# A change to a kernel

A Trainium2 kernel in Tile for eight cores. Each change is traced through the code before it is run; then its result is given, and at the end why.

## The inputs

From the reference program:

~~~python
D_MODEL = 1024
BATCH = 1
SEQ = 1024
DEPTH = 1
GRID_W = 64
CTX_LEN = 256
EPS = 1e-6
N_MOD = 6
D_RNN = 1024
RG_BLOCKS = 8
RG_BLOCK = D_RNN // RG_BLOCKS
CONV_W = 4
CONV_PAD_L = 2
RG_C = 8.0
MLA_HEADS = 8
QK_NOPE = 64
QK_ROPE = 32
V_HEAD = 64
Q_LORA = 256
KV_LORA = 128
ROPE_BASE = 10000.0
ATTN_SCALE = (QK_NOPE + QK_ROPE) ** -0.5
Q_BLOCK = 128
N_BRANCH = 2
N_EXPERTS = 16
CAPACITY_FACTOR = 2
D_EXPERT = 1024
SPLIT_POINTS = (D_RNN, 2 * D_RNN, 2 * D_RNN + Q_LORA, 2 * D_RNN + Q_LORA + KV_LORA, 2 * D_RNN + Q_LORA + KV_LORA + QK_ROPE)
D_IN = 2 * D_RNN + Q_LORA + KV_LORA + QK_ROPE + N_BRANCH * D_MODEL
kernel_name = "hybrid_rglru_mla_ecmoe_diffusion_layer"
~~~

The reference program's inputs, by name, type and shape, before any split over the cores:

~~~text
x: bfloat16 [1, 1024, 1024]
c: bfloat16 [1, 1024]
ctx: bfloat16 [1, 256, 1024]
c_ctx: bfloat16 [1024]
w_ada: bfloat16 [1, 1024, 6144]
b_ada: bfloat16 [1, 6144]
g_norm1: bfloat16 [1, 1024]
g_norm2: bfloat16 [1, 1024]
w_in: bfloat16 [1, 1024, 4512]
conv_w: bfloat16 [1, 4, 1024]
conv_b: bfloat16 [1, 1024]
rg_wa: bfloat16 [1, 2, 8, 128, 128]
rg_ba: bfloat16 [1, 2, 1024]
rg_wx: bfloat16 [1, 2, 8, 128, 128]
rg_bx: bfloat16 [1, 2, 1024]
rg_lambda: bfloat16 [1, 2, 1024]
w_rnn_out: bfloat16 [1, 1024, 1024]
g_q_lora: bfloat16 [1, 256]
w_uq: bfloat16 [1, 256, 768]
g_kv_lora: bfloat16 [1, 128]
w_uk: bfloat16 [1, 128, 512]
w_uv: bfloat16 [1, 128, 512]
g_q_nope: bfloat16 [1, 64]
g_q_rope: bfloat16 [1, 32]
g_k_nope: bfloat16 [1, 64]
g_k_rope: bfloat16 [1, 32]
w_mla_out: bfloat16 [1, 512, 1024]
w_o: bfloat16 [1, 1024, 1024]
w_router: bfloat16 [1, 1024, 16]
w_e_gate: bfloat16 [1, 16, 1024, 1024]
w_e_up: bfloat16 [1, 16, 1024, 1024]
w_e_down: bfloat16 [1, 16, 1024, 1024]
~~~

## The kernel

This version passes the check below.

~~~python
import numpy as np
from concourse import mybir
import concourse.bass as bass
import concourse.kernels.custom_comms.mesh as mesh
from concourse.libnrt import PhysicalAddress, get_dma_mask_from_physical, logical_to_physical_core_id
AF = mybir.ActivationFunctionType
ALU = mybir.AluOpType
AX = mybir.AxisListType
BF = mybir.dt.bfloat16
F16 = mybir.dt.float16
F32 = mybir.dt.float32
U32 = mybir.dt.uint32
RG = [list(range(8))]
A8 = ("core_a", "core_b", "hbm")
SCALE = 96.0 ** -0.5
EPS = 1e-6
def input_shard_spec():
    return {
        "x": (None, A8, None),
        "ctx": (None, A8, None),
        "w_uq": (None, None, A8),
        "w_uk": (None, None, A8),
        "w_uv": (None, None, A8),
        "conv_w": (None, None, A8),
        "conv_b": (None, A8),
        "rg_wa": (None, None, A8, None, None),
        "rg_ba": (None, None, A8),
        "rg_wx": (None, None, A8, None, None),
        "rg_bx": (None, None, A8),
        "rg_lambda": (None, None, A8),
        "w_rnn_out": (None, None, A8),
        "w_mla_out": (None, None, A8),
        "w_e_gate": (None, A8, None, None),
        "w_e_up": (None, A8, None, None),
        "w_e_down": (None, A8, None, None),
    }
def _rope_tables():
    t = np.arange(1024)
    row = (t // 64).astype(np.float64)
    col = (t % 64).astype(np.float64)
    inv = 10000.0 ** (-np.arange(8, dtype=np.float64) / 8)
    ang = np.concatenate([row[:, None] * inv, col[:, None] * inv], axis=1)
    return np.concatenate([np.cos(ang), np.sin(ang)], axis=1).astype(np.float32)
def kernel(tc, ins, outs):
    nc = tc.nc
    out = outs[0]
    V, S, P, T = nc.vector, nc.scalar, nc.gpsimd, nc.tensor
    def gather(o, i, pat="R p f -> S p R f", stream=None):
        mesh.tile_mesh_einops_device(tc, o, i, repeat=pat, replica_groups=RG, stream=stream)
    def a2a(o, i, pat="R p S f -> S p R f"):
        mesh.tile_mesh_einops_device(tc, o, i, rearrange=pat, replica_groups=RG)
    tri = (np.arange(128)[None, :] > np.arange(128)[:, None]).astype(np.float32) * np.float32(1e-30)
    cst_np = np.concatenate([np.eye(128, dtype=np.float32), tri, np.tile(np.arange(128, dtype=np.float32), (128, 1))], axis=1)
    cst_d = nc.inline_tensor(cst_np, name="const_tab")
    rope_d = nc.inline_tensor(_rope_tables(), name="rope_tab")
    pid = nc.sync.partition_id()
    SYNC = mybir.DependencyInfo(mybir.DependencyClass.Sync, mybir.DependencyReason.DATA)
    with (
        tc.sbuf_pool(name="big", bufs=1) as M,
        tc.sbuf_pool(name="cst", bufs=1) as C,
        tc.psum_pool(name="ps", bufs=1) as PS,
    ):
        def pa(dt=F32, name="pa"):
            return PS.tile([128, 512 if dt == F32 else 1024], dt, name=name, tag="a", bufs=5)
        def ps3(name="sps"):
            return PS.tile([128, 3, 512], F32, name=name, tag="S", bufs=1)
        def dma(o, i, eng=None, after=None):
            ins_ = (eng or nc.sync).dma_start(out=o, in_=i)
            if after is not None:
                tc.add_manual_dep(ins_.ins, after.ins.name, SYNC, reason="bandwidth")
            return ins_
        E_cm = tc.sbuf_pool(name="early", bufs=1)
        E = E_cm.__enter__()
        xo = C.tile([128, 1024], BF, name="xo")
        dma(xo[:], ins["x"][0, :, :], S)
        cc = E.tile([128, 2, 8], BF, name="cc")
        dma(cc[:, 0, :], ins["c"][0, :].rearrange("(p k) -> p k", k=8))
        dma(cc[:, 1, :], ins["c_ctx"][:].rearrange("(p k) -> p k", k=8))
        cst = C.tile([128, 384], F32, name="cst")
        idf, tri, iot = cst[:, 0:128], cst[:, 128:256], cst[:, 256:384]
        wad = M.tile([128, 8, 256], BF, name="wad", tag="B4")
        wadb = M.tile([128, 8, 512], BF, name="wadb", tag="B5")
        w_ada = ins["w_ada"][0, :, :].rearrange("(p k) n -> p k n", k=8)
        dma(wad[:], w_ada[:, :, bass.ds(pid * 256, 256)])
        dma(cst[:], cst_d[:, :], S)
        co = E.tile([32, 1024], BF, name="co", tag="gl")
        dma(co[:], ins["ctx"][0, :, :], S)
        vrow = E.tile([32, 128], BF, name="vrow", tag="rt")
        V.memset(vrow[:], 0.0)
        vrowb = E.tile([32, 128], BF, name="vrowb", tag="krs")
        V.memset(vrowb[:], 0.0)
        b_ada = ins["b_ada"][0, :].rearrange("(v n) -> v n", n=128)
        dma(vrow[0:2, :], b_ada[bass.ds(pid * 2, 2), :])
        dma(vrow[2:6, :], b_ada[bass.ds(pid * 4 + 16, 4), :])
        dma(vrow[6:14, :], ins["g_norm1"][0, :].rearrange("(v n) -> v n", n=128), S)
        dma(vrow[14:22, :], ins["g_norm2"][0, :].rearrange("(v n) -> v n", n=128), S)
        dma(vrowb[0:4, :], ins["conv_w"][0, :, :], P)
        dma(vrowb[4:5, :], ins["conv_b"][0:1, :], P)
        dma(vrowb[5:7, :], ins["rg_ba"][0, :, :], P)
        dma(vrowb[7:9, :], ins["rg_bx"][0, :, :], P)
        dma(vrowb[9:11, :], ins["rg_lambda"][0, :, :], P)
        dma(vrowb[11:13, :], ins["g_q_lora"][0, :].rearrange("(a n) -> a n", a=2), P)
        dma(vrowb[13:14, :], ins["g_kv_lora"][0:1, :], P)
        dma(vrowb[14:15, 0:64], ins["g_q_nope"][0:1, :], P)
        dma(vrowb[15:16, 0:64], ins["g_k_nope"][0:1, :], P)
        gkr = E.tile([128, 32], BF, name="gkr")
        dma(gkr[:], ins["g_k_rope"][0:1, :].to_broadcast([128, 32]), P)
        gqr = E.tile([128, 32], BF, name="gqr")
        dma(gqr[:], ins["g_q_rope"][0:1, :].to_broadcast([128, 32]), P)
        w_in = ins["w_in"][0, :, :].rearrange("(k p) n -> p k n", p=128)
        w416 = E.tile([128, 8, 416], BF, name="w416", tag="F4")
        dma(w416[:], w_in[:, :, 2048:2464])
        win = E.tile([128, 4, 8, 128], BF, name="win")
        ENG = mybir.EngineType
        man = tc.manual_schedule(engines={ENG.PE, ENG.Activation, ENG.DVE, ENG.Pool})
        man.__enter__()
        idb = C.tile([128, 128], BF, name="idb")
        idh = C.tile([128, 128], F16, name="idh")
        iot16 = C.tile([128, 128], F16, name="iot16")
        one1 = C.tile([128, 2], F16, name="one1")
        lnhalf = E.tile([128, 2], F32, name="lnhalf")
        gcol = E.tile([128, 2], F32, name="gcol")
        KTh = E.tile([97, 1280], F16, name="KTh")
        KTl = E.tile([96, 1280], F16, name="KTl")
        vaug = E.tile([128, 10, 128], F16, name="vaug")
        qt = M.tile([128, 4096], F32, name="qt", tag="B6")
        qs = qt[:, 0:768].rearrange("p (r d) -> p r d", r=8)
        kn = qt[:, 768:1408].rearrange("p (r d) -> p r d", r=10)
        sqq = qt[:, 1408:2176].rearrange("p (r d) -> p r d", r=8)
        sqk = qt[:, 2176:2816].rearrange("p (r d) -> p r d", r=10)
        qn = qt[:, 2816:3584].rearrange("p (r d) -> p r d", r=8)
        ra = qt[:, 3584:4096].rearrange("p (i r d) -> p i r d", i=4, r=8)
        r4 = qt[:, 1408:1920].rearrange("p (i r d) -> p i r d", i=4, r=8)
        P.memset(KTh[96:97, :], 1.0)
        P.memset(vaug[:, :, 64:128], 1.0)
        V.memset(one1[:], 1.0)
        V.memset(lnhalf[:, 0:1], float(np.log(0.5)))
        V.memset(lnhalf[:, 1:2], float(np.float32(1.0) + np.float32(2.0 ** -23)))
        V.memset(gcol[:, 0:1], SCALE)
        mhalf = C.tile([128, 4], F32, name="mhalf")
        P.memset(mhalf[:], -0.5)
        def rstd(o, ss, n):
            np_, w = ss.shape[0], ss.shape[1]
            P.tensor_scalar(o, ss, 1.0 / n, EPS, op0=ALU.mult, op1=ALU.add)
            P.tensor_tensor(o, o, mhalf[0:np_, 0:w], op=ALU.pow)
        def warm(n):
            wps = PS.tile([128, 512], F32, name="wps", tag="S", bufs=3)
            for _ in range(n):
                T.matmul(wps[:], idb[:], xo[:, 0:512], start=True, stop=True)
        LNEXP = "natural_log_exp_and_others"
        S.preload_act_table_set(LNEXP)
        junk = E.tile([128, 1024], F16, name="junk", tag="H1")
        ss1 = E.tile([128, 1], F32, name="ss1")
        ss2 = E.tile([32, 1], F32, name="ss2")
        rs1 = E.tile([128, 1], F32, name="rs1")
        rs2 = E.tile([32, 1], F32, name="rs2")
        xn = E.tile([128, 1024], F32, name="xn", tag="F2")
        cn = E.tile([32, 1024], F32, name="cn", tag="F3")
        se = E.tile([128, 2, 8], F32, name="se")
        sr = E.tile([128, 2, 8], F32, name="sr")
        sil = E.tile([128, 8, 4], F16, name="sil")
        S.activation(junk[:], xo[:], AF.Square, accum_out=ss1[:])
        S.activation(se[:], cc[:], AF.Exp, scale=-1.0)
        rstd(rs1[:], ss1[:], 1024)
        S.activation(junk[0:32, :], co[:], AF.Square, accum_out=ss2[:])
        rstd(rs2[:], ss2[:], 1024)
        V.tensor_copy(idb[:], idf)
        V.tensor_scalar_add(se[:], se[:], 1.0)
        V.reciprocal(sr[:], se[:])
        V.tensor_mul(se[:], sr[:], cc[:])
        for j in range(2):
            V.tensor_copy(sil[:, :, 2 * j], se[:, j, :])
            V.tensor_sub(sil[:, :, 2 * j + 1], se[:, j, :], sil[:, :, 2 * j])
        V.tensor_scalar_mul(xn[:], xo[:], rs1[:])
        warm(12)
        pv = pa(BF)
        vT = C.tile([128, 54], F32, name="vT")
        T.transpose(pv[:, 0:32], vrow[:, :], idb[0:32, 0:32])
        pm = pa()
        for j in range(2):
            for k in range(8):
                T.matmul(pm[:, 4 * j:4 * j + 4], wad[:, k, 128 * j:128 * j + 128], sil[:, k, :], start=k == 0, stop=k == 7)
        V.tensor_copy(vT[:, 0:22], pv[:, 0:22])
        msA = E.tile([128, 2, 2], F32, name="msA")
        msB = E.tile([128, 4], F32, name="msB")
        V.tensor_reduce(msA[:], pm[:, 0:8].rearrange("p (v j h) -> p v j h", v=2, h=2), axis=AX.X, op=ALU.add)
        t_m = V.tensor_add(msA[:], msA[:], vT[:, 0:2].unsqueeze(2).to_broadcast([128, 2, 2]))
        modA_ = C.tile([128, 8, 2, 2], F32, name="modA_")
        gather(modA_[:].rearrange("p r j l -> p r (j l)"), msA[:].rearrange("p j l -> p (j l)"))
        dma(win[:, 0], w_in[:, :, bass.ds(pid * 128, 128)], after=t_m)
        rope_o = E.tile([128, 32], F32, name="rope_o")
        dma(rope_o[:], rope_d[bass.ds(pid * 128, 128), :], after=t_m)
        rope_a = E.tile([128, 8, 32], F32, name="rope_a")
        dma(rope_a[:], rope_d[:, :].rearrange("(r p) j -> p r j", p=128), after=t_m)
        wuq = E.tile([128, 2, 96], BF, name="wuq")
        dma(wuq[:], ins["w_uq"][0, :, :].rearrange("(a p) n -> p a n", p=128), after=t_m)
        wukv = E.tile([128, 128], BF, name="wukv")
        dma(wukv[:, 0:64], ins["w_uk"][0, :, :], after=t_m)
        dma(wukv[:, 64:128], ins["w_uv"][0, :, :], after=t_m)
        wg = E.tile([128, 4, 128], BF, name="wg")
        dma(wg[:, 0:2, :], ins["rg_wa"][0, :, 0, :, :].rearrange("d i j -> i d j"), after=t_m)
        dma(wg[:, 2:4, :], ins["rg_wx"][0, :, 0, :, :].rearrange("d i j -> i d j"), after=t_m)
        V.tensor_scalar_mul(cn[:], co[:], rs2[:])
        px = []
        for g in range(2):
            p = pa(name="px")
            for k in range(4):
                T.transpose(p[:, 128 * k:128 * k + 128], xn[:, 128 * (4 * g + k):128 * (4 * g + k) + 128], idf)
            px.append(p)
        pc = pa()
        for k in range(8):
            T.transpose(pc[:, 32 * k:32 * k + 32], cn[:, 128 * k:128 * k + 128], idf[0:32, 0:32])
        V.tensor_copy(idh[:], idf)
        V.tensor_copy(iot16[:], iot)
        mA = modA_[:].rearrange("p r j l -> p (r j) l").rearrange("p (v k) l -> p v k l", v=2)
        modA = C.tile([128, 8, 2], F32, name="modA")
        V.scalar_tensor_tensor(modA[:], mA[:, 1], 1.0, vT[:, 6:14].unsqueeze(2).to_broadcast([128, 8, 2]), op0=ALU.add, op1=ALU.mult)
        hT = E.tile([128, 8, 160], F32, name="hT", tag="F1")
        hhi = E.tile([128, 8, 160], F16, name="hhi", tag="H2")
        hlo = E.tile([128, 8, 160], F16, name="hlo", tag="H3")
        xall = M.tile([128, 8, 8, 160], F16, name="xall", tag="B3")
        for g in range(2):
            sl = slice(4 * g, 4 * g + 4)
            pcg = pc[:, 128 * g:128 * g + 128].rearrange("p (k t) -> p k t", k=4)
            for k in (1, 3):
                kk = 4 * g + k
                S.activation(hT[:, kk, 0:128], px[g][:, 128 * k:128 * k + 128], AF.Identity, scale=modA[:, kk, 0:1], bias=mA[:, 0, kk, 0:1])
            V.tensor_mul(hT[:, sl, 128:160], pcg, modA[:, sl, 1:2].to_broadcast([128, 4, 32]))
            V.tensor_add(hT[:, sl, 128:160], hT[:, sl, 128:160], mA[:, 0, sl, 1:2].to_broadcast([128, 4, 32]))
            for k in (0, 2):
                kk = 4 * g + k
                V.tensor_scalar(hT[:, kk, 0:128], px[g][:, 128 * k:128 * k + 128], modA[:, kk, 0:1], mA[:, 0, kk, 0:1], op0=ALU.mult, op1=ALU.add)
        for g in range(2):
            sl = slice(4 * g, 4 * g + 4)
            if g == 0:
                S.copy(hhi[:, sl], hT[:, sl])
                P.tensor_sub(hlo[:, sl], hT[:, sl], hhi[:, sl])
            else:
                V.tensor_copy(hhi[:, sl], hT[:, sl])
                V.tensor_sub(hlo[:, sl], hT[:, sl], hhi[:, sl])
        gather(xall[:].rearrange("p r k t -> p r (k t)"), hhi[:].rearrange("p k t -> p (k t)"))
        warm(6)
        pz = pa()
        pzc = pa()
        for i, hh in enumerate((hhi, hlo)):
            for k in range(8):
                T.matmul(pz[:, 0:416], hh[:, k, 0:128], w416[:, k, :], start=i == 0 and k == 0, stop=i == 1 and k == 7)
        for i, hh in enumerate((hhi, hlo)):
            for k in range(8):
                T.matmul(pzc[0:32, 0:160], hh[:, k, 128:160], w416[:, k, 256:416], start=i == 0 and k == 0, stop=i == 1 and k == 7)
        pvb = pa(BF)
        T.transpose(pvb[:, 0:32], vrowb[:, :], idb[0:32, 0:32])
        zo = E.tile([128, 416], F32, name="zo")
        zc = E.tile([32, 160], F32, name="zc")
        sq = E.tile([128, 3], F32, name="sq")
        sqc = E.tile([32, 2], F32, name="sqc")
        rq = E.tile([128, 3], F32, name="rq")
        rqc = E.tile([32, 2], F32, name="rqc")
        krr = E.tile([128, 32], F32, name="krr")
        rt = E.tile([128, 4, 16], F32, name="rt", tag="rt")
        S.activation(junk[:, 0:256], pz[:, 0:256], AF.Square, scale=256 ** -0.5, accum_out=sq[:, 0:1])
        S.activation(junk[:, 256:384], pz[:, 256:384], AF.Square, scale=128 ** -0.5, accum_out=sq[:, 1:2])
        S.activation(junk[:, 384:416], pz[:, 384:416], AF.Square, scale=32 ** -0.5, accum_out=sq[:, 2:3])
        rstd(rq[:], sq[:], 1.0)
        S.activation(junk[0:32, 512:640], pzc[0:32, 0:128], AF.Square, scale=128 ** -0.5, accum_out=sqc[:, 0:1])
        S.activation(junk[0:32, 640:672], pzc[0:32, 128:160], AF.Square, scale=32 ** -0.5, accum_out=sqc[:, 1:2])
        rstd(rqc[:], sqc[:], 1.0)
        V.tensor_copy(vT[:, 22:54], pvb[:, 0:32])
        for i, (tb, gg) in enumerate(((0, 0), (1, 1), (1, 0), (0, 1))):
            P.tensor_mul(ra[:, i], rope_a[:, :, 16 * tb:16 * tb + 16], gqr[:, 16 * gg:16 * gg + 16].unsqueeze(1).to_broadcast([128, 8, 16]))
        V.tensor_scalar_mul(gcol[0:64, 0:1], vT[0:64, 36:37], SCALE)
        dg = E.tile([128, 4, 128], BF, name="dg", tag="dg")
        for k in range(4):
            V.tensor_scalar_mul(dg[:, k, :], idb[:], vT[:, 22 + k:23 + k])
        V.tensor_scalar_mul(zo[:, 0:256], pz[:, 0:256], rq[:, 0:1])
        V.tensor_scalar_mul(zo[:, 256:384], pz[:, 256:384], rq[:, 1:2])
        V.scalar_tensor_tensor(zo[:, 384:416], pz[:, 384:416], rq[:, 2:3], gkr[:], op0=ALU.mult, op1=ALU.mult)
        P.tensor_mul(rt[:, 0, :], zo[:, 384:400], rope_o[:, 0:16])
        P.tensor_mul(rt[:, 1, :], zo[:, 400:416], rope_o[:, 16:32])
        P.tensor_mul(rt[:, 2, :], zo[:, 384:400], rope_o[:, 16:32])
        P.tensor_mul(rt[:, 3, :], zo[:, 400:416], rope_o[:, 0:16])
        P.tensor_sub(krr[:, 0:16], rt[:, 0, :], rt[:, 1, :])
        P.tensor_add(krr[:, 16:32], rt[:, 2, :], rt[:, 3, :])
        V.tensor_scalar_mul(zc[:, 0:128], pzc[0:32, 0:128], rqc[:, 0:1])
        V.scalar_tensor_tensor(zc[:, 128:160], pzc[0:32, 128:160], rqc[:, 1:2], gkr[0:32, :], op0=ALU.mult, op1=ALU.mult)
        pt1 = pa()
        pt2 = pa()
        for a in range(2):
            T.transpose(pt1[:, 128 * a:128 * a + 128], zo[:, 128 * a:128 * a + 128], idf)
        T.transpose(pt1[:, 256:384], zo[:, 256:384], idf)
        T.transpose(pt1[:, 384:416], zc[:, 0:128], idf[0:32, 0:32])
        T.transpose(pt2[0:32, 128:160], zc[:, 128:160], idf[0:32, 0:32])
        T.transpose(pt2[0:32, 0:128], krr[:], idf)
        cs = E.tile([128, 832], F16, name="cs")
        krs = E.tile([32, 320], F16, name="krs", tag="krs")
        for a in range(2):
            S.activation(cs[:, 128 * a:128 * a + 128], pt1[:, 128 * a:128 * a + 128], AF.Copy, scale=vT[:, 33 + a:34 + a])
        S.activation(cs[:, 512:672], pt1[:, 256:416], AF.Copy, scale=vT[:, 35:36])
        for a in range(2):
            V.scalar_tensor_tensor(cs[:, 256 + 128 * a:384 + 128 * a], pt1[:, 128 * a:128 * a + 128], vT[:, 33 + a:34 + a], cs[:, 128 * a:128 * a + 128], op0=ALU.mult, op1=ALU.subtract)
        V.scalar_tensor_tensor(cs[:, 672:832], pt1[:, 256:416], vT[:, 35:36], cs[:, 512:672], op0=ALU.mult, op1=ALU.subtract)
        call = M.tile([128, 8, 832], F16, name="call", tag="B4")
        gather(call[:], cs[:])
        S.copy(krs[:, 0:160], pt2[0:32, 0:160])
        V.tensor_sub(krs[:, 160:320], pt2[0:32, 0:160], krs[:, 0:160])
        kra = E.tile([96, 8, 320], F16, name="kra", tag="F3")
        gather(kra[64:96, :, :], krs[:, :])
        sp = E.tile([128, 6], F32, name="sp")
        V.tensor_scalar(sp[:, 2:4], vT[:, 31:33], -1.0, 0.0, op0=ALU.mult, op1=ALU.max)
        V.scalar_tensor_tensor(sp[:, 0:2], sp[:, 2:4], 2.0, vT[:, 31:33], op0=ALU.mult, op1=ALU.add)
        S.activation(sp[:, 0:2], sp[:, 0:2], AF.Exp, scale=-1.0)
        S.activation(sp[:, 0:2], sp[:, 0:2], AF.Ln, bias=1.0)
        V.tensor_add(sp[:, 4:6], sp[:, 0:2], sp[:, 2:4])
        sc4 = E.tile([128, 2], F32, name="sc4")
        V.tensor_scalar_mul(sc4[:], sp[:, 4:6], -4.0)
        hb = E.tile([128, 4], F32, name="hb")
        V.tensor_scalar_mul(hb[:, 0:4], vT[:, 27:31], 0.5)
        zr = E.tile([128, 1286], F16, name="zr", tag="H2")
        for a, b in ((0, 2), (1026, 1029), (1285, 1286)):
            V.memset(zr[:, a:b], 0.0)
        for h in range(2):
            p = pa()
            for k in range(8):
                t_z = T.matmul(p[:], win[:, 0, k, :], xall[:, 4 * h:4 * h + 4, k, 0:128], start=k == 0, stop=k == 7)
            S.copy(zr[:, 2 + 512 * h:514 + 512 * h], p[:])
        p = pa()
        for k in range(8):
            T.matmul(p[:, 0:256], win[:, 0, k, :], xall[:, :, k, 128:160], start=k == 0, stop=k == 7)
        S.copy(zr[:, 1029:1285], p[:, 0:256])
        for i, off in ((1, 1024), (2, 2464), (3, 3488)):
            dma(win[:, i], w_in[:, :, bass.ds(pid * 128 + off, 128)], after=t_z)
        dma(wadb[:], w_ada[:, :, bass.ds(pid * 512 + 2048, 512)], after=t_z)
        wrnn = E.tile([128, 8, 128], BF, name="wrnn")
        dma(wrnn[:], ins["w_rnn_out"][0, :, :].rearrange("(r p) n -> p r n", p=128), after=t_z)
        wmla = E.tile([64, 8, 128], BF, name="wmla")
        dma(wmla[:], ins["w_mla_out"][0, :, :].rearrange("(r d) n -> d r n", d=64), after=t_z)
        wrt = C.tile([128, 8, 16], BF, name="wrt")
        dma(wrt[:], ins["w_router"][0, :, :].rearrange("(k p) e -> p k e", p=128), after=t_z)
        xc = E.tile([128, 1280], F16, name="xc", tag="H1")
        SEG = ((0, 512, 0), (512, 512, 512), (1024, 256, 1027))
        for o0, ln, b0 in SEG:
            p = pa()
            for k in range(4):
                T.matmul(p[:, 0:ln], dg[:, k, :], zr[:, b0 + k:b0 + k + ln], start=k == 0, stop=k == 3)
            V.tensor_scalar_add(xc[:, o0:o0 + ln], p[:, 0:ln], vT[:, 26:27])
        tt = E.tile([128, 2, 1280], F16, name="tt", tag="F5")
        av = [E.tile([128, 1280], F32, name=f"a{d}", tag=("F1", "F2")[d]) for d in range(2)]
        def gate(g):
            for o0, ln, b0 in SEG:
                p = pa()
                T.matmul(p[:, 0:ln], wg[:, g, :], xc[:, o0:o0 + ln], start=True, stop=True)
                dst = av[g][:, o0:o0 + ln] if g < 2 else tt[:, g - 2, o0:o0 + ln]
                S.activation(dst, p[:, 0:ln], AF.Tanh, scale=0.5, bias=hb[:, g:g + 1])
        for dst, c0 in ((KTh, 0), (KTl, 160)):
            V.tensor_copy(dst[64:96, 0:1024].rearrange("p (r t) -> p r t", r=8), kra[64:96, :, c0:c0 + 128])
            V.tensor_copy(dst[64:96, 1024:1280].rearrange("p (r t) -> p r t", r=8), kra[64:96, :, c0 + 128:c0 + 160])
        ckc = E.tile([128, 2, 8, 32], F16, name="ckc", tag="dg")
        for lo in range(2):
            V.tensor_copy(ckc[:, lo], call[:, :, 640 + 160 * lo:672 + 160 * lo])
        def kt(tile_, j, np_):
            return tile_[0:np_, 128 * j:128 * j + 128]
        def ck(j, lo):
            b0 = 672 if lo else 512
            if j < 8:
                return call[:, j, b0:b0 + 128]
            return ckc[:, lo, 4 * (j - 8):4 * (j - 8) + 4, :].rearrange("p r t -> p (r t)")
        for g in range(2):
            p = pa()
            for r in range(4):
                for j, (c0, a) in enumerate(((0, 0), (128, 1), (256, 0), (384, 1))):
                    t_q = T.matmul(p[:, 96 * r:96 * r + 96], call[:, 4 * g + r, c0:c0 + 128], wuq[:, a, :], start=j == 0, stop=j == 3)
            pr4 = p[:, 0:384].rearrange("p (r d) -> p r d", r=4)
            S.activation(sqq[:, 4 * g:4 * g + 4, :], pr4, AF.Square)
            V.tensor_copy(qs[:, 4 * g:4 * g + 4, :], pr4)
        for g, (j0, nj) in enumerate(((0, 4), (4, 4), (8, 2))):
            p = pa()
            for j in range(nj):
                T.matmul(p[:, 128 * j:128 * j + 128], ck(j0 + j, 0), wukv[:], start=True, stop=False)
                T.matmul(p[:, 128 * j:128 * j + 128], ck(j0 + j, 1), wukv[:], start=False, stop=True)
            pv_ = p[:, 0:128 * nj].rearrange("p (j d) -> p j d", j=nj)
            S.activation(sqk[:, j0:j0 + nj, :], pv_[:, :, 0:64], AF.Square)
            V.tensor_copy(kn[:, j0:j0 + nj, :], pv_[:, :, 0:64])
            S.copy(vaug[:, j0:j0 + nj, 0:64], pv_[:, :, 64:128])
        wo = M.tile([128, 8, 1024], BF, name="wo", tag="B0")
        wo_src = ins["w_o"][0, :, :].rearrange("(r p) n -> p r n", p=128)
        for q in range(4):
            dma(wo[:, 2 * q:2 * q + 2, :], wo_src[:, 2 * q:2 * q + 2, :], after=t_q)
        wex = {}
        def load_expert(nm, e, tag, after=None):
            t = M.tile([128, 8, 1024], BF, name=f"we_{nm}{e}", tag=tag)
            src = ins["w_e_" + nm][0, e, :, :].rearrange("(k p) n -> p k n", p=128)
            for q in range(4):
                dma(t[:, 2 * q:2 * q + 2, :], src[:, 2 * q:2 * q + 2, :], after=after)
            wex[nm, e] = t
        load_expert("gate", 0, "B1", t_q)
        load_expert("up", 0, "B2", t_q)
        load_expert("down", 0, "B5", t_q)
        gl = E.tile([128, 1024], F16, name="gl", tag="gl")
        tg = E.tile([128, 2, 1024], F16, name="tg")
        def gate_proj(w, h):
            dst = gl[:] if w == 1 else tg[:, w - 2]
            p = pa()
            for k in range(8):
                T.matmul(p[:], win[:, w, k, :], xall[:, 4 * h:4 * h + 4, k, 0:128], start=k == 0, stop=k == 7)
            S.activation(dst[:, 512 * h:512 * h + 512], p[:], AF.Gelu_apprx_tanh if w == 1 else AF.Tanh, scale=1.0 if w == 1 else 0.5)
        st = E.tile([128, 26], F32, name="st")
        rst = E.tile([128, 26], F32, name="rst")
        V.tensor_reduce(st[:, 16:26], sqk[:], axis=AX.X, op=ALU.add)
        V.tensor_reduce(st[:, 0:8], sqq[:, :, 0:64], axis=AX.X, op=ALU.add)
        V.tensor_reduce(st[:, 8:16], sqq[:, :, 64:96], axis=AX.X, op=ALU.add)
        V.tensor_scalar_mul(st[:, 8:16], st[:, 8:16], 2.0)
        U32 = mybir.dt.uint32
        nt = E.tile([128, 26], F32, name="nt")
        V.tensor_scalar(st[:], st[:], 1.0 / 64, EPS, op0=ALU.mult, op1=ALU.add)
        V.tensor_scalar(nt[:].bitcast(U32), st[:].bitcast(U32), 1, None, op0=ALU.logical_shift_right)
        V.tensor_scalar(rst[:].bitcast(U32), nt[:].bitcast(U32), -1, 0x5F3759DF, op0=ALU.mult, op1=ALU.add)
        for _ in range(3):
            V.tensor_mul(nt[:], rst[:], rst[:])
            V.tensor_mul(nt[:], nt[:], st[:])
            V.tensor_scalar(nt[:], nt[:], -0.5, 1.5, op0=ALU.mult, op1=ALU.add)
            V.tensor_mul(rst[:], rst[:], nt[:])
        bv = [E.tile([128, 1280], F32, name=f"b{d}", tag=("F3", "F4")[d]) for d in range(2)]
        def coef_u(d):
            V.scalar_tensor_tensor(tt[:, d, :], tt[:, d, :], 1.0, xc[:], op0=ALU.add, op1=ALU.mult)
        def coef(d):
            S.activation(av[d][:], av[d][:], AF.Exp, scale=sc4[:, d:d + 1], bias=sc4[:, d:d + 1])
            P.tensor_mul(bv[d][:], av[d][:], av[d][:])
        def coef2(d):
            S.activation(bv[d][:], bv[d][:], AF.Ln, scale=-1.0, bias=lnhalf[:, 1:2])
            S.activation(bv[d][:], bv[d][:], AF.Exp, scale=0.5, bias=lnhalf[:, 0:1])
            P.tensor_mul(bv[d][:], tt[:, d, :], bv[d][:])
        S.preload_act_table(AF.Gelu_apprx_tanh)
        gate(0)
        gate(1)
        gate_proj(1, 0)
        gate_proj(1, 1)
        S.preload_act_table_set("exp_and_others")
        V.tensor_mul(kn[:], kn[:], rst[:, 16:26].unsqueeze(2).to_broadcast([128, 10, 64]))
        V.tensor_mul(qn[:, :, 0:64], qs[:, :, 0:64], rst[:, 0:8].unsqueeze(2).to_broadcast([128, 8, 64]))
        V.tensor_mul(qs[:, :, 64:96], qs[:, :, 64:96], rst[:, 8:16].unsqueeze(2).to_broadcast([128, 8, 32]))
        x1 = qs[:, :, 64:80]
        x2 = qs[:, :, 80:96]
        V.tensor_mul(r4[:, 0], x1, ra[:, 0])
        V.tensor_mul(r4[:, 1], x2, ra[:, 1])
        V.tensor_mul(r4[:, 2], x1, ra[:, 2])
        V.tensor_mul(r4[:, 3], x2, ra[:, 3])
        V.tensor_sub(qn[:, :, 64:80], r4[:, 0], r4[:, 1])
        V.tensor_add(qn[:, :, 80:96], r4[:, 2], r4[:, 3])
        QTh = E.tile([97, 1024], F16, name="QTh")
        QTl = E.tile([96, 1024], F16, name="QTl")
        for g, (j0, nj) in enumerate(((0, 4), (4, 4), (8, 2))):
            p = pa()
            for j in range(nj):
                T.transpose(p[0:64, 128 * j:128 * j + 128], kn[:, j0 + j, :], idf)
            o1, o2 = KTh[0:64, 128 * j0:128 * (j0 + nj)], KTl[0:64, 128 * j0:128 * (j0 + nj)]
            pi = p[0:64, 0:128 * nj]
            S.activation(o1, pi, AF.Copy, scale=vT[0:64, 37:38])
            V.scalar_tensor_tensor(o2, pi, vT[0:64, 37:38], o1, op0=ALU.mult, op1=ALU.subtract)
        gate(2)
        for g in range(2):
            p = pa()
            for r in range(4):
                T.transpose(p[0:96, 128 * r:128 * r + 128], qn[:, 4 * g + r, :], idf)
            sl = slice(512 * g, 512 * g + 512)
            S.activation(QTh[0:96, sl], p[0:96, :], AF.Copy, scale=gcol[0:96, 0:1])
            V.scalar_tensor_tensor(QTl[:, sl], p[0:96, :], gcol[0:96, 0:1], QTh[0:96, sl], op0=ALU.mult, op1=ALU.subtract)
        nm = E.tile([128, 8, 97], F16, name="nm", tag="H3")
        P.memset(nm[:], 0.0)
        n3 = E.tile([128, 8, 3], F32, name="n3")
        def s_block(b):
            for i, (k0, kl) in enumerate(((0, 512), (512, 512), (1024, 256))):
                sps = PS.tile([128, 512], F32, name="sps", tag="S", bufs=3)
                T.matmul(sps[:, 0:kl], QTh[0:96, 128 * b:128 * b + 128], KTh[0:96, k0:k0 + kl], start=True, stop=True)
                V.tensor_reduce(n3[:, b, i:i + 1], sps[:, 0:kl], axis=AX.X, op=ALU.max)
        def s_row(h):
            sl = slice(4 * h, 4 * h + 4)
            V.tensor_reduce(nm[:, sl, 96], n3[:, sl, :], axis=AX.X, op=ALU.max, negate=True)
            p = pa(F16)
            for r in range(4):
                T.transpose(p[0:97, 128 * r:128 * r + 128], nm[:, 4 * h + r, :], idh[:])
            V.tensor_copy(QTh[96:97, 512 * h:512 * h + 512], p[96:97, 0:512])
        G2 = C.tile([128, 8], F32, name="G2")
        mb = C.tile([128, 2, 1024], F16, name="mb")
        mB16 = C.tile([128, 4, 8], F16, name="mB16")
        def mod_rows(i, v):
            p = pa(F16)
            for k in range(8):
                T.transpose(p[:, 128 * k:128 * k + 128], mB16[:, v, k:k + 1].to_broadcast([128, 128]), idh[:])
            V.tensor_copy(mb[:, i, :], p[:])
        s_block(0)
        coef(0)
        gate(3)
        s_block(1)
        coef(1)
        gate_proj(2, 0)
        s_block(2)
        gate_proj(2, 1)
        s_block(3)
        gate_proj(3, 0)
        s_row(0)
        coef_u(0)
        coef_u(1)
        gate_proj(3, 1)
        S.preload_act_table_set(LNEXP)
        pm = pa()
        for j in range(4):
            for k in range(8):
                T.matmul(pm[:, 2 * j:2 * j + 2], wadb[:, k, 128 * j:128 * j + 128], sil[:, k, 0:2], start=k == 0, stop=k == 7)
        V.tensor_reduce(msB[:], pm[:, 0:8].rearrange("p (v h) -> p v h", h=2), axis=AX.X, op=ALU.add)
        V.tensor_add(msB[:], msB[:], vT[:, 2:6])
        modB_ = C.tile([128, 8, 4], F32, name="modB_")
        gather(modB_[:], msB[:])
        mB = modB_[:].rearrange("p r j -> p (r j)").rearrange("p (v k) -> p v k", v=4)
        def scan(d):
            a, b = av[d], bv[d]
            if d == 0:
                V.tensor_tensor_scan(b[:, 1024:1280], a[:, 1024:1280], b[:, 1024:1280], 0.0, op0=ALU.mult, op1=ALU.add)
                V.tensor_tensor_scan(b[:, 0:1024], a[:, 0:1024], b[:, 0:1024], b[:, 1279:1280], op0=ALU.mult, op1=ALU.add)
            else:
                V.tensor_tensor_scan(b[:, 1024:1280][:, ::-1], a[:, 1024:1280][:, ::-1], b[:, 1024:1280][:, ::-1], 0.0, op0=ALU.mult, op1=ALU.add)
                V.tensor_tensor_scan(b[:, 0:1024][:, ::-1], a[:, 0:1024][:, ::-1], b[:, 0:1024][:, ::-1], b[:, 1024:1025], op0=ALU.mult, op1=ALU.add)
        atall = M.tile([64, 8, 1024], F16, name="atall", tag="B4")
        mer = E.tile([128, 1024], F16, name="mer", tag="H1")
        mall = C.tile([128, 8, 128], F16, name="mall")
        wos = wo[:].bitcast(F16)
        def attend(h, extra):
            sl = slice(512 * h, 512 * h + 512)
            o = pa(name="o_acc")
            prs = []
            for j in range(12):
                if j < 10:
                    p = pa()
                    T.matmul(p[:], kt(KTh, j, 97), QTh[:, sl], start=True, stop=False)
                    T.matmul(p[:], kt(KTh, j, 96), QTl[:, sl], start=False, stop=False)
                    T.matmul(p[:], kt(KTl, j, 96), QTh[0:96, sl], start=False, stop=True)
                    pr = E.tile([128, 512], F16, name="pr", bufs=4)
                    S.activation(pr[:], p[:], AF.Exp)
                    prs.append(pr)
                if j >= 2:
                    T.matmul(o[:], vaug[:, j - 2, :], prs[j - 2][:], start=j == 2, stop=j == 11)
                for f in extra.get(j, ()):
                    f()
            lg = E.tile([64, 512], F32, name="lg", tag="F1")
            S.activation(lg[:], o[64:128, :], AF.Ln)
            S.activation(lg[:], lg[:], AF.Exp, scale=-1.0)
            ao = E.tile([64, 512], F16, name="ao", bufs=2)
            V.tensor_mul(ao[:], o[0:64, :], lg[:])
            gather(atall[:, :, sl], ao[:])
        rnn = E.tile([128, 1024], F16, name="rnn", tag="H2")
        rnall = M.tile([128, 8, 1024], F16, name="rnall", tag="B3")
        def rnn_out():
            V.tensor_add(bv[0][:, 0:1024], bv[0][:, 0:1024], bv[1][:, 0:1024])
            V.tensor_mul(rnn[:], bv[0][:, 0:1024], gl[:])
            gather(rnall[:], rnn[:])
        def wo_scale(r):
            (P if r in (1, 4, 7) else V).tensor_mul(wos[:, r, :], wo[:, r, :], mb[:, 0, :])
        def mod_prep():
            V.tensor_copy(mB16[:], mB)
            V.tensor_scalar_mul(mB16[:, 0, :], mB[:, 0, :], 0.5)
            V.scalar_tensor_tensor(G2[:], mB[:, 2, :], 1.0, vT[:, 14:22], op0=ALU.add, op1=ALU.mult)
        attend(0, {
            0: [lambda: s_block(4), lambda: coef2(0)],
            1: [lambda: s_block(5)],
            2: [lambda: s_block(6), lambda: coef2(1)],
            3: [lambda: s_block(7)],
            5: [lambda: s_row(1), lambda: scan(0)],
            6: [mod_prep],
            7: [lambda: scan(1)],
        })
        rnn_out()
        pmA = E.tile([128, 1024], F32, name="pmA", tag="F5")
        def merge(h, g, first):
            w, src = ((wrnn, rnall), (wmla, atall))[g]
            sl = slice(512 * h, 512 * h + 512)
            p = pa()
            for r in range(8):
                T.matmul(p[:], w[:, r, :], src[:, r, sl], start=r == 0, stop=r == 7)
            if first:
                V.scalar_tensor_tensor(pmA[:, sl], tg[:, g, sl], 1.0, p[:], op0=ALU.add, op1=ALU.mult)
            else:
                t2 = E.tile([128, 512], F32, name="t2", tag="F2")
                V.scalar_tensor_tensor(t2[:], tg[:, g, sl], 1.0, p[:], op0=ALU.add, op1=ALU.mult)
                V.tensor_add(mer[:, sl], t2[:], pmA[:, sl])
        wr32 = C.tile([128, 8, 16], F32, name="wr32")
        gw = C.tile([128, 8, 16], F32, name="gw")
        lc = C.tile([128, 16], F32, name="lc")
        def router_prep():
            V.tensor_copy(wr32[:], wrt[:])
            V.tensor_mul(gw[:], wr32[:], G2[:].unsqueeze(2).to_broadcast([128, 8, 16]))
        def router_const():
            p = pa()
            for k in range(8):
                T.matmul(p[:, 0:16], mB[:, 1, k:k + 1].to_broadcast([128, 128]), wr32[:, k, :], start=k == 0, stop=k == 7)
            V.tensor_copy(lc[:], p[:, 0:16])
        load_expert("gate", 1, "B6", t_q)
        attend(1, {
            4: [lambda: mod_rows(0, 0)],
            6: [lambda: [wo_scale(r) for r in range(8)]],
            7: [lambda: mod_rows(1, 3)],
            8: [router_prep],
        })
        merge(0, 1, True)
        merge(0, 0, False)
        merge(1, 0, True)
        merge(1, 1, False)
        a2a(mall[:], mer[:].rearrange("p (s t) -> p s t", s=8))
        router_const()
        warm(5)
        E_cm.__exit__(None, None, None)
        L_cm = tc.sbuf_pool(name="late", bufs=1)
        L = L_cm.__enter__()
        xwp = []
        xw = L.tile([128, 1024], F32, name="xw")
        xwT = L.tile([128, 8, 128], F32, name="xwT", tag="xwT")
        sqT = L.tile([128, 8, 128], F32, name="sqT", tag="rowx1")
        ones = L.tile([128, 1], F32, name="ones")
        V.memset(ones[:], 1.0)
        for g in range(2):
            p = pa()
            for k in range(4):
                kk = 4 * g + k
                dst = p[:, 128 * k:128 * k + 128]
                T.matmul(dst, xo[:, 128 * kk:128 * kk + 128], idb[:], start=True, stop=False)
                for r in range(8):
                    T.matmul(dst, wos[:, r, 128 * kk:128 * kk + 128], mall[:, r, :], start=False, stop=r == 7)
            p4 = p[:].rearrange("p (k t) -> p k t", k=4)
            V.tensor_copy(xwT[:, 4 * g:4 * g + 4, :], p4)
            S.activation(sqT[:, 4 * g:4 * g + 4, :], p4, AF.Square)
        pl = pa()
        for k in range(8):
            T.matmul(pl[:, 0:16], xwT[:, k, :], gw[:, k, :], start=k == 0, stop=k == 7)
        pq = pa()
        for k in range(8):
            T.matmul(pq[:, 0:1], sqT[:, k, :], ones[:], start=k == 0, stop=k == 7)
        ss3 = L.tile([128, 1], F32, name="ss3")
        V.tensor_copy(ss3[:], pq[:, 0:1])
        rs3 = L.tile([128, 1], F32, name="rs3")
        rstd(rs3[:], ss3[:], 1024)
        xn2 = L.tile([128, 1024], F16, name="xn2", tag="xn2")
        for g in range(2):
            pw = pa()
            sl = slice(512 * g, 512 * g + 512)
            T.matmul(pw[:], idb[:], xo[:, sl], start=True, stop=False)
            for r in range(8):
                T.matmul(pw[:], mall[:, r, :], wos[:, r, sl], start=False, stop=r == 7)
            xwp.append(pw)
        lgt = L.tile([128, 16], F32, name="lgt")
        V.scalar_tensor_tensor(lgt[:], pl[:, 0:16], rs3[:], lc[:], op0=ALU.mult, op1=ALU.add)
        mx = L.tile([128, 1], F32, name="mx")
        V.tensor_reduce(mx[:], lgt[:], axis=AX.X, op=ALU.max, negate=True)
        sm = L.tile([128, 1], F32, name="sm")
        S.activation(lgt[:], lgt[:], AF.Exp, bias=mx[:], accum_out=sm[:])
        V.reciprocal(sm[:], sm[:])
        aff = L.tile([128, 8, 2], F32, name="aff")
        V.tensor_scalar_mul(aff[:].rearrange("p s e -> p (s e)"), lgt[:], sm[:])
        afa = L.tile([128, 8, 2], F32, name="afa")
        a2a(afa[:], aff[:])
        for g in range(2):
            sl = slice(512 * g, 512 * g + 512)
            S.activation(xn2[:, sl], xwp[g][:], AF.Copy, scale=rs3[:])
            V.tensor_copy(xw[:, sl], xwp[g][:])
        h2a = M.tile([128, 8, 1024], F16, name="h2a", tag="B4")
        gather(h2a[:], xn2[:])
        af16 = L.tile([128, 2, 8, 2], F16, name="af16")
        O = {}
        rxs = {}
        Gss = {}
        def rows(e):
            rx = L.tile([128, 2048], F32, name=f"rowx{e}", tag=f"rowx{e}")
            rxs[e] = rx
            for g in range(2):
                p = pa()
                for k in range(4):
                    T.transpose(p[:, 128 * k:128 * k + 128], afa[:, 4 * g + k, e:e + 1].to_broadcast([128, 128]), idf)
                S.copy(rx[:, 1024 + 512 * g:1536 + 512 * g], p[:])
        def greater(e):
            rx = rxs[e]
            Gs = L.tile([128, 8, 1024], F16, name="G", bufs=2)
            Gss[e] = Gs
            dd = L.tile([128, 8, 128], F32, name="dd", tag="xwT")
            for g in range(2):
                V.tensor_scalar(rx[:, 512 * g:512 * g + 512], rx[:, 1024 + 512 * g:1536 + 512 * g], float(1.0 - 2.0 ** -24), -1e-38, op0=ALU.mult, op1=ALU.add)
                bs = slice(4 * g, 4 * g + 4)
                rv = rx[:, 1024 + 512 * g:1536 + 512 * g].rearrange("p (b t) -> p b t", b=4)
                P.tensor_sub(dd[:, bs, :], rv, afa[:, bs, e:e + 1].to_broadcast([128, 4, 128]))
                P.tensor_sub(dd[:, bs, :], dd[:, bs, :], tri.unsqueeze(1).to_broadcast([128, 4, 128]))
            def diag(g):
                bs = slice(4 * g, 4 * g + 4)
                V.tensor_scalar(Gs[:, bs, 896:1024], dd[:, bs, :], 0.0, None, op0=ALU.is_lt)
            for b in range(8):
                d1 = 128 * b + 128
                if b in (4, 6):
                    diag((b - 4) // 2)
                t_g = V.tensor_scalar(Gs[:, b, 0:896], rx[:, d1:d1 + 896], afa[:, b, e:e + 1], None, op0=ALU.is_lt)
                if b == 0:
                    t_o[0] = t_g
        def ranks(e):
            V.tensor_copy(af16[:, e, :, 0], afa[:, :, e])
            V.tensor_sub(af16[:, e, :, 1], afa[:, :, e], af16[:, e, :, 0])
            Gs = Gss[e]
            rks = L.tile([128, 8], F32, name="rks", bufs=2)
            rk16 = L.tile([128, 8], F16, name="rk16", bufs=2)
            for h, bl in enumerate((range(0, 6), range(6, 8))):
                rk = PS.tile([128, 512], F32, name="rk", tag="S", bufs=3)
                for i in range(8):
                    for b in bl:
                        x0 = (128 * i - 128 * b - 128) % 1024
                        T.matmul(rk[:, i:i + 1], Gs[:, b, x0:x0 + 128], one1[:, 0:1], start=b == bl[0], stop=b == bl[-1])
                if h == 0:
                    V.tensor_copy(rks[:], rk[:, 0:8])
                else:
                    V.tensor_add(rk16[:], rks[:], rk[:, 0:8])
            o = L.tile([128, 8, 128], F16, name=f"O{e}")
            V.tensor_tensor(o[:], iot16[:].unsqueeze(1).to_broadcast([128, 8, 128]), rk16[:].unsqueeze(2).to_broadcast([128, 8, 128]), op=ALU.is_equal)
            O[e] = o
        def pick(e):
            xgT = L.tile([128, 8, 128], F16, name=f"xgT{e}")
            for g in range(2):
                p = pa()
                for k in range(4):
                    for b in range(8):
                        T.matmul(p[:, 128 * k:128 * k + 128], h2a[:, b, 128 * (4 * g + k):128 * (4 * g + k) + 128], O[e][:, b, :], start=b == 0, stop=b == 7)
                for k in range(4):
                    kk = 4 * g + k
                    if e == 0 or k % 2:
                        S.activation(xgT[:, kk, :], p[:, 128 * k:128 * k + 128], AF.Identity, scale=G2[:, kk:kk + 1], bias=mB[:, 1, kk:kk + 1])
                    else:
                        V.tensor_scalar(xgT[:, kk, :], p[:, 128 * k:128 * k + 128], G2[:, kk:kk + 1], mB[:, 1, kk:kk + 1], op0=ALU.mult, op1=ALU.add)
            return xgT
        OTa, gv = [], []
        hidT = [L.tile([128, 8, 128], F16, name=f"hidT{e}", tag=("xwT", "hidT1")[e]) for e in range(2)]
        def expert_up(e, xgT, g):
            pgt = pa()
            pup = pa()
            for w, p in (("gate", pgt), ("up", pup)):
                for f in range(4):
                    c0 = 512 * g + 128 * f
                    for k in range(8):
                        T.matmul(p[:, 128 * f:128 * f + 128], wex[w, e][:, k, c0:c0 + 128], xgT[:, k, :], start=k == 0, stop=k == 7)
            sg = L.tile([128, 512], F16, name="sg", bufs=2)
            S.activation(sg[:], pgt[:], AF.Silu)
            V.tensor_mul(hidT[e][:, 4 * g:4 * g + 4, :].rearrange("p k t -> p (k t)"), sg[:], pup[:])
        def scatter_prep(e):
            p = pa(F16)
            for b in range(8):
                T.transpose(p[:, 128 * b:128 * b + 128], O[e][:, b, :], idh[:])
            ot = L.tile([128, 1024], F16, name=f"OT{e}", tag=("xn2", "OT1")[e])
            S.copy(ot[:], p[:])
            ota = L.tile([128, 8, 128], F16, name=f"OTa{e}", tag=f"rowx{e}")
            a2a(ota[:], ot[:].rearrange("p (s t) -> p s t", s=8))
            OTa.append(ota)
            p = pa()
            for b in range(8):
                T.matmul(p[:, 0:2], O[e][:, b, :], af16[:, e, b, :], start=b == 0, stop=b == 7)
            gp = L.tile([128, 2], F32, name=f"gp{e}")
            V.tensor_copy(gp[:], p[:, 0:2])
            g1 = L.tile([128, 1], F32, name=f"gv{e}")
            V.tensor_add(g1[:], gp[:, 0:1], gp[:, 1:2])
            gv.append(g1)
        t_o = [None]
        warm(8)
        rows(0)
        greater(0)
        load_expert("up", 1, "B3", t_o[0])
        load_expert("down", 1, "B0", t_o[0])
        S.preload_act_table(AF.Silu)
        rows(1)
        ranks(0)
        greater(1)
        xg0 = pick(0)
        scatter_prep(0)
        expert_up(0, xg0, 0)
        ranks(1)
        expert_up(0, xg0, 1)
        scatter_prep(1)
        ya = [M.tile([128, 8, 1024], F16, name=f"ya{e}", tag=("B1", "B2")[e]) for e in range(2)]
        def down(e, c0, n, sem=None):
            p = pa()
            for k in range(8):
                T.matmul(p[:, 0:n], hidT[e][:, k, :], wex["down", e][:, k, c0:c0 + n], start=k == 0, stop=k == 7)
            y_ = L.tile([128, 512], F16, name="y", bufs=4)
            V.scalar_tensor_tensor(y_[:, 0:n], p[:, 0:n], gv[e][:], mb[:, 1, c0:c0 + n], op0=ALU.mult, op1=ALU.mult)
            dst = ya[e][:, :, c0:c0 + n]
            if sem is None:
                gather(dst, y_[:, 0:n])
            else:
                inc = cx.remote_dma_broadcast_einops(dst, y_[:, 0:n], remote_sem=sem, repeat="R p f -> S p R f")
                cx.wait_inc(sem, inc, acquire=[dst])
        xg1 = pick(1)
        down(0, 0, 512)
        down(0, 512, 512)
        oall = M.tile([128, 4, 8, 256], BF, name="oall", tag="B5")
        P.memset(oall[:], 0.0)
        expert_up(1, xg1, 0)
        expert_up(1, xg1, 1)
        outv = out[0, :, :].rearrange("(r p) d -> p r d", p=128)
        fob = L.tile([128, 1024], BF, name="fob", tag="junk3")
        acc = [PS.tile([128, 512], F32, name="acc", tag="S", bufs=3) if q < 3 else pa(name="acc") for q in range(4)]
        def scatter(e, q):
            for r in range(8):
                T.matmul(acc[q][:, 0:256], OTa[e][:, r, :], ya[e][:, r, 256 * q:256 * q + 256], start=e == 0 and r == 0, stop=e == 1 and r == 7)
        cx_cm = tc.collective(replica_groups=RG, shared_outs=[ya[1][:], oall[:]], sems=8)
        cx = cx_cm.__enter__()
        scatter(0, 0)
        for q in range(4):
            down(1, 256 * q, 256, cx.sems[q])
        for q in range(4):
            sl = slice(256 * q, 256 * q + 256)
            dst = acc[q][:, 0:256]
            if q < 3:
                scatter(0, q + 1)
            scatter(1, q)
            V.tensor_add(fob[:, sl], xw[:, sl], dst)
        man.__exit__(None, None, None)
        for arm in tc.SwitchCoreId([ENG.Pool], n=256):
            base, rank = arm.logical - arm.logical % 8, arm.logical % 8
            phys = [logical_to_physical_core_id(base + r, arm.node_id_4, trn_type="TRN2") for r in range(8)]
            masks = [get_dma_mask_from_physical(p, phys[0]) for p in phys]
            to = PhysicalAddress.from_phys(phys[0])
            for q in range(4):
                cx.remote_dma(oall[:, q, rank, :], fob[:, 256 * q:256 * q + 256], remote_sem=cx.sems[4 + q], pid=to.pnc, routing_id=to.rid, dma_engine_mask=masks[rank])
            if rank == 0:
                for q in range(4):
                    cx.wait_inc(cx.sems[4 + q], sum(m.bit_count() for m in masks), acquire=[oall[:, q]])
        cx_cm.__exit__(None, None, None)
        for q in range(4):
            dma(outv[:, :, 256 * q:256 * q + 256], oall[:, q])
        L_cm.__exit__(None, None, None)
~~~

## The check

Each version is built for the chip and then run in the instruction-level simulator with its race detector on. The run must end, and the outputs must be finite and agree with the reference within bounds. A version can fail by a data race, a semaphore race, a deadlock, NaN or inf, wrong values, a read of memory that it has not written, or a refusal by the build. The simulator fills memory that was never written with NaN and refuses most reads of bytes that still belong to an earlier tile. Tile gives a tile its slot at its first write; tiles of one tag take their slots in the order in which the code first writes them, while other ready work may be reordered; a deadlock over slots is found when the kernel is built. The race detector takes semaphore waits and drains, with what follows from them, as order. Queue order serves between TensorE's matmuls and transposes, except in the row-tile case below; on another engine it does not order a compute instruction's write after an earlier compute instruction's read, whatever the distance. It also counts as data races, when nothing orders them, two engines on one PSUM bank and 32-partition quadrant, reads included; two matmuls from different row tiles of one tiling mode into one bank and quadrant; and two Pool instructions in which different Q7 cores both read or both write the same 16 partitions, the cores being counted from each operand's start partition. A wait on an engine's compute instruction covers its earlier compute instructions. Most reads of SBUF or PSUM bytes last written under another tensor's name are refused, padding included.

## Change 1, to the kernel above

~~~diff
--- before.py
+++ after.py
@@ -609,41 +609,34 @@
         E_cm.__exit__(None, None, None)
         L_cm = tc.sbuf_pool(name="late", bufs=1)
         L = L_cm.__enter__()
-        xwp = []
         xw = L.tile([128, 1024], F32, name="xw")
+        ssp = L.tile([128, 2], F32, name="ssp")
+        junk3 = L.tile([128, 1024], F16, name="junk3", tag="junk3")
         xwT = L.tile([128, 8, 128], F32, name="xwT", tag="xwT")
-        sqT = L.tile([128, 8, 128], F32, name="sqT", tag="rowx1")
-        ones = L.tile([128, 1], F32, name="ones")
-        V.memset(ones[:], 1.0)
-        for g in range(2):
-            p = pa()
-            for k in range(4):
-                kk = 4 * g + k
-                dst = p[:, 128 * k:128 * k + 128]
-                T.matmul(dst, xo[:, 128 * kk:128 * kk + 128], idb[:], start=True, stop=False)
-                for r in range(8):
-                    T.matmul(dst, wos[:, r, 128 * kk:128 * kk + 128], mall[:, r, :], start=False, stop=r == 7)
-            p4 = p[:].rearrange("p (k t) -> p k t", k=4)
-            V.tensor_copy(xwT[:, 4 * g:4 * g + 4, :], p4)
-            S.activation(sqT[:, 4 * g:4 * g + 4, :], p4, AF.Square)
-        pl = pa()
-        for k in range(8):
-            T.matmul(pl[:, 0:16], xwT[:, k, :], gw[:, k, :], start=k == 0, stop=k == 7)
-        pq = pa()
-        for k in range(8):
-            T.matmul(pq[:, 0:1], sqT[:, k, :], ones[:], start=k == 0, stop=k == 7)
-        ss3 = L.tile([128, 1], F32, name="ss3")
-        V.tensor_copy(ss3[:], pq[:, 0:1])
-        rs3 = L.tile([128, 1], F32, name="rs3")
-        rstd(rs3[:], ss3[:], 1024)
-        xn2 = L.tile([128, 1024], F16, name="xn2", tag="xn2")
         for g in range(2):
             pw = pa()
             sl = slice(512 * g, 512 * g + 512)
             T.matmul(pw[:], idb[:], xo[:, sl], start=True, stop=False)
             for r in range(8):
-                T.matmul(pw[:], mall[:, r, :], wos[:, r, sl], start=False, stop=r == 7)
-            xwp.append(pw)
+                t_w = T.matmul(pw[:], mall[:, r, :], wos[:, r, sl], start=False, stop=r == 7)
+            V.tensor_copy(xw[:, sl], pw[:])
+            S.activation(junk3[:, sl], pw[:], AF.Square, accum_out=ssp[:, g:g + 1])
+        for g in range(2):
+            p = pa()
+            for k in range(4):
+                T.transpose(p[:, 128 * k:128 * k + 128], xw[:, 128 * (4 * g + k):128 * (4 * g + k) + 128], idf)
+            if g:
+                S.copy(xwT[:, 4 * g:4 * g + 4, :], p[:].rearrange("p (k t) -> p k t", k=4))
+            else:
+                V.tensor_copy(xwT[:, 4 * g:4 * g + 4, :], p[:].rearrange("p (k t) -> p k t", k=4))
+        ss3 = L.tile([128, 1], F32, name="ss3")
+        V.tensor_add(ss3[:], ssp[:, 0:1], ssp[:, 1:2])
+        rs3 = L.tile([128, 1], F32, name="rs3")
+        rstd(rs3[:], ss3[:], 1024)
+        xn2 = L.tile([128, 1024], F16, name="xn2", tag="xn2")
+        pl = pa()
+        for k in range(8):
+            T.matmul(pl[:, 0:16], xwT[:, k, :], gw[:, k, :], start=k == 0, stop=k == 7)
         lgt = L.tile([128, 16], F32, name="lgt")
         V.scalar_tensor_tensor(lgt[:], pl[:, 0:16], rs3[:], lc[:], op0=ALU.mult, op1=ALU.add)
         mx = L.tile([128, 1], F32, name="mx")
@@ -655,10 +648,7 @@
         V.tensor_scalar_mul(aff[:].rearrange("p s e -> p (s e)"), lgt[:], sm[:])
         afa = L.tile([128, 8, 2], F32, name="afa")
         a2a(afa[:], aff[:])
-        for g in range(2):
-            sl = slice(512 * g, 512 * g + 512)
-            S.activation(xn2[:, sl], xwp[g][:], AF.Copy, scale=rs3[:])
-            V.tensor_copy(xw[:, sl], xwp[g][:])
+        S.activation(xn2[:], xw[:], AF.Copy, scale=rs3[:])
         h2a = M.tile([128, 8, 1024], F16, name="h2a", tag="B4")
         gather(h2a[:], xn2[:])
         af16 = L.tile([128, 2, 8, 2], F16, name="af16")
@@ -784,13 +774,13 @@
             if sem is None:
                 gather(dst, y_[:, 0:n])
             else:
-                inc = cx.remote_dma_broadcast_einops(dst, y_[:, 0:n], remote_sem=sem, repeat="R p f -> S p R f")
+                inc = cx.remote_dma_broadcast_einops(dst, y_[:, 0:n], remote_sem=sem, local_sem=cx.sems[8], repeat="R p f -> S p R f")
                 cx.wait_inc(sem, inc, acquire=[dst])
+                cx.wait_inc(cx.sems[8], 16, acquire_for_writing=[y_[:, 0:n]])
         xg1 = pick(1)
         down(0, 0, 512)
         down(0, 512, 512)
-        oall = M.tile([128, 4, 8, 256], BF, name="oall", tag="B5")
-        P.memset(oall[:], 0.0)
+        oall = h2a[:].bitcast(BF)
         expert_up(1, xg1, 0)
         expert_up(1, xg1, 1)
         outv = out[0, :, :].rearrange("(r p) d -> p r d", p=128)
@@ -799,7 +789,7 @@
         def scatter(e, q):
             for r in range(8):
                 T.matmul(acc[q][:, 0:256], OTa[e][:, r, :], ya[e][:, r, 256 * q:256 * q + 256], start=e == 0 and r == 0, stop=e == 1 and r == 7)
-        cx_cm = tc.collective(replica_groups=RG, shared_outs=[ya[1][:], oall[:]], sems=8)
+        cx_cm = tc.collective(replica_groups=RG, shared_outs=[ya[1][:], oall], sems=9)
         cx = cx_cm.__enter__()
         scatter(0, 0)
         for q in range(4):
@@ -818,11 +808,11 @@
             masks = [get_dma_mask_from_physical(p, phys[0]) for p in phys]
             to = PhysicalAddress.from_phys(phys[0])
             for q in range(4):
-                cx.remote_dma(oall[:, q, rank, :], fob[:, 256 * q:256 * q + 256], remote_sem=cx.sems[4 + q], pid=to.pnc, routing_id=to.rid, dma_engine_mask=masks[rank])
+                cx.remote_dma(oall[:, rank, 256 * q:256 * q + 256], fob[:, 256 * q:256 * q + 256], remote_sem=cx.sems[4 + q], pid=to.pnc, routing_id=to.rid, dma_engine_mask=masks[rank])
             if rank == 0:
                 for q in range(4):
-                    cx.wait_inc(cx.sems[4 + q], sum(m.bit_count() for m in masks), acquire=[oall[:, q]])
+                    cx.wait_inc(cx.sems[4 + q], sum(m.bit_count() for m in masks), acquire=[oall[:, :, 256 * q:256 * q + 256]])
         cx_cm.__exit__(None, None, None)
         for q in range(4):
-            dma(outv[:, :, 256 * q:256 * q + 256], oall[:, q])
+            dma(outv[:, :, 256 * q:256 * q + 256], oall[:, :, 256 * q:256 * q + 256])
         L_cm.__exit__(None, None, None)
~~~

### Trace

1. The hunks in order.
- Late start: `sqT`, `ones`, `pq` and the transposed matmuls go. `ssp` [128,2] and `junk3` (tag "junk3") come. `pw` is computed first, then copied to `xw`, squared, and transposed into `xwT`.
- `xn2` is made by one ScalarE activation from `xw` instead of two from PSUM.
- `down` gains `local_sem=cx.sems[8]` and a second `wait_inc` of 16 on it with `acquire_for_writing`.
- `oall` becomes `h2a[:].bitcast(BF)`, shape [128,8,1024], tag B4. The memset and the B5 tile go.
- The collective passes `oall` and `sems=9`.
- The remote write indexes `[:, rank, 256q:256q+256]`; the acquire and the output DMA index `[:, :, 256q:256q+256]`.

2. Arithmetic of `pw`. For g=0, `T.matmul(pw[:], idb[:], xo[:, sl], start=True...)` puts x rows into 512 columns, one bank. Eight matmuls then add `mall[:, r, :]`.T @ `wos[:, r, sl]`, with stop at r=7. g=1 does the same for columns 512..1023 in another slot. These are the same sums that the removed tail used, so `xw` holds tokens by features in fp32, as before.

3. Does `xwT` still mean the same? For g=0, k=0 the transpose of `xw[:, 0:128]` lands in `p[:, 0:128]`. For g=1, k=3 it reads 896:1024 into `p[:, 384:512]`. The copy goes to `xwT[:, 4g:4g+4, :]`, so `xwT[f, kk, t] = xw[t, 128kk+f]`, the value that the old matmul built. Both operands, `xw` and `idf`, are fp32, and the output tile is fp32. The logits `xwT[:, k, :]` against `gw[:, k, :]` therefore keep their meaning.

4. Sum of squares. The Square activation writes `accum_out=ssp[:, g:g+1]` for each half, and `V.tensor_add(ss3[:], ssp[:, 0:1], ssp[:, 1:2])` joins them. `rstd(..., 1024)` divides by 1024. Both columns are written before the read. `junk3` is F16 and is never read; the accumulator sums fp32 results by the Trainium skill's page "ScalarE activation tables: per-element evaluation and per-set limits". The old total was the same sum taken through `ones`.

5. PSUM slots, tag "a", bufs=5. First writes now run pw0, pw1, p0, p1, pl, where there were p0, p1, pl, pq, pw0, pw1. pw0 and pw1 are freed by the `xw` copy and the Square. p0 needs only `xw[:, 0:512]`, whose producer needs pw0. On PE the order is pw0, pw1, transposes g=0, transposes g=1, pl. On DVE it is xw half 0, xw half 1, copy of p0. On ScalarE it is Square 0, Square 1, copy of p1. No instruction waits on one behind it in its own queue, so no slot cycle forms. The following `rows(0)` tiles reuse pw slots, which have readers already issued.

6. Two engines read pw0: `V.tensor_copy(xw...)` and the Square. Could that be a bank collision? The generated dependencies serialise any same-bank pair of two engines within a tensor, and neither instruction sits in a critical section. They run one after the other.

7. Tags in the late pool. "xwT" holds `xwT` (4096 B), then `dd` and `hidT0`; `pl` reads `xwT` before `dd` is written. "rowx1" loses `sqT` and starts with `rx` of e=1. "junk3" holds `junk3` (2048 B), then `fob` (2048 B), so its size is unchanged. `fob` is written long after Square 1. `ones` goes and `ssp` comes, so the space hardly moves. `xn2` then `OT0` share a tag as before.

8. `S.activation(xn2[:], xw[:], AF.Copy, scale=rs3[:])` reads 1024 fp32 elements of SBUF with a [128,1] fp32 scale, which is legal for ScalarE. Both halves of `xw` are written. `xw` is later read by `V.tensor_add(fob...)` and has no other writer.

9. `oall` as a view of `h2a`. Sizes: 8·1024·2 = 16384 B for each. Nothing later takes tag B4, so `h2a` keeps its slot until the end. The last ordinary readers are the matmuls of `xg1 = pick(1)`, traced before `tc.collective(...)`. Can a peer's `cx.remote_dma(oall[:, rank, ...])` land in core 0 while `pick(1)` still reads there? The entry names `shared_outs=[ya[1][:], oall]`, and the collective's ready signals, which peers wait for, depend on earlier accesses of those bytes. `ya[1]` relies on this in the same way, since its slot B2 held `we_up0`. Moreover, core r sends its `fob` only after `acc[q]`, which needs `ya[1]` columns from every core, core 0 included. Those come from core 0's `down(1, ...)`, which needs `hidT[1]`, which needs `xg1`, hence the completion of `pick(1)` on core 0. Even without the entry handshake, the dataflow orders the write after the last read.

10. Indices on core 0. Core r writes `oall[:, r, 256q:256q+256]`, for example r=0,q=0 → 0:256, r=3,q=2 → row 3, 512:768, and r=7,q=3 → row 7, 768:1024. The 32 pieces are disjoint and cover the tile. The acquire for q covers `oall[:, :, 256q:...]` with the sum over eight masks. The output DMA goes to `outv[:, :, 256q...]` with shape [128,8,256] on both sides. Output row 128r+p takes slot r. Correct.

11. Other cores no longer have zeros: they send `h2a` reinterpreted to their own `out`. Is this NaN? An fp16 number's five exponent bits are the top of bf16's eight, and all eight are ones only if the five are, meaning fp16 inf or NaN. Normalised rows are small, so the words are finite. The bytes were written by the gather into the same tile, so nothing unwritten is read. Cores 1..7 held zeros in the passing version, which cannot match a reference, so their copies are evidently not compared. If the copies were added up, this would matter; the printed lines do not show it.

12. `cx.sems[8]`. There are four broadcasts, each followed by `wait_inc(sem, inc...)` and `wait_inc(cx.sems[8], 16, ...)`. Can broadcast 1's increments meet wait 0? Pool is under the manual schedule, so its order is code order: send 0, wait remote 0, wait local 0, send 1. If the waits sit there, send 1 issues only after the full 16 of send 0, and the count moves 16, 32, 48, 64 with no overlap. The size of the local increment and the waiting engine are not printed; a DMA completion count of 16 fits. `sems=9` covers index 8.

13. The `y` ring, bufs=4: tiles 0,1 belong to `down(0)` and tiles 2..5 to `down(1)`. Tiles 4,5 reuse slots 0,1, whose gathers are tracked. No slot of a `cx` send is reused, so the new acquire adds waiting only. The remote wait for q needs each peer's send q, and every peer reaches it after its own wait q-1, so there is no circle.

14. Weighing. The router and normalisation rewrite keeps values and order. The riskiest new access is the peers' write into core 0's `h2a` bytes. It is closed by `shared_outs=[ya[1][:], oall]` together with the chain through `ya[1]`. What remains open is the unseen increment of `local_sem` and whether the other cores' outputs are looked at. The forecast is that the version passes.

Verdict before the run: it passes the check (chance of passing: 75 in 100).

### Result

The version passed the check.

## Why change 1 passed

A near version failed with a semaphore race:

~~~text
concourse.bass_interp.WorkerRaceCondition: Worker process crashed during simulation: 2 (exit code 1), 3 (exit code 1), 4 (exit code 1), 5 (exit code 1), 6 (exit code 1), 8 (exit code 1)
Worker 2 raised bass_rust.SemaphoreRace: Pool (I-6467) clears semaphore 107:collective_6_88 from 96 to 0 but is not ordered after these increments of it, which may then land after it:
Pool (I-2057) (incremented it to 48)
Pool (I-2070) (incremented it to 64)
Pool (I-2083) (incremented it to 80)
Pool (I-2096) (incremented it to 96)
(The other workers' errors are in this exception's `raised`, and on stderr.)
~~~

From that version to this one:

~~~diff
--- before.py
+++ after.py
@@ -777,4 +777,5 @@
                 inc = cx.remote_dma_broadcast_einops(dst, y_[:, 0:n], remote_sem=sem, local_sem=cx.sems[8], repeat="R p f -> S p R f")
                 cx.wait_inc(sem, inc, acquire=[dst])
+                cx.wait_inc(cx.sems[8], 16, acquire_for_writing=[y_[:, 0:n]])
         xg1 = pick(1)
         down(0, 0, 512)
~~~

The change could most easily have broken at the new completion semaphore. `local_sem=cx.sems[8]` makes each of the four `down(1, ...)` sends raise a count on this core when its source has been read. `cx.wait_inc(cx.sems[8], 16, acquire_for_writing=[y_[:, 0:n]])` keeps it right.

The rule comes from settled facts about the tools: `wait_inc` executes nothing by default, but it announces a count, and every announced count is waited for before a Tile kernel ends.

The near version lacks only that line. It raised the semaphore without announcing anything, and its message says Pool "clears semaphore 107:collective_6_88 from 96 to 0" unordered after four Pool increments, to 48, 64, 80 and 96. Four increments of 16 match the four sends, and the one line that cures the fault declares counts on `cx.sems[8]` alone, so 107 is `cx.sems[8]`; the message does not name it so, and its starting 32 is unexplained by the printed lines. With the line present, 4 × 16 = 64 are announced and waited for, so the clear follows them.

`sems=9` makes index 8 exist. The kernel before the change passed no `local_sem`, so it had no such increments.

The aliased `oall` also holds: peers send `fob` only after `ya[1]` data that core 0 produces after `pick(1)` has read `h2a`.

On a chip. No chip run of this version is shown, and a pass in the simulator leaves that open.

The trace in hindsight. The forecast was right, but the semaphore was closed by a wrong cause. Steps 9 and 10 closed the `oall` alias soundly.

Step 12, "send 1 issues only after the full 16 of send 0", is false: this `wait_inc` holds no engine, so sends may overlap. It never asked what orders the final clear, the place where the near version failed.

Step 13, "every peer reaches it after its own wait q-1", is false for the same reason. Its conclusion of no circle stands. Its claim that "the new acquire adds waiting only" is also false: the line announces the counts, and without them the clear at the end is unordered.

Step 12 left the size of the local increment open. The near message's steps of 16 settle it. Step 11's "evidently not compared" was a guess; the pass shows only that the other cores' bytes did no harm in this check. Step 9's ready signals rest on unprinted lines, but its dataflow argument does not.

To carry over. When a collective send gains a `local_sem`, check that a `wait_inc` announces each of its counts, since with neither that nor another wait for them nothing orders the semaphore's later clear after the increments; do not count on a `wait_inc` that executes nothing, as by default, to space the sends.
